# A change to a kernel

A Trainium2 kernel in raw Bass for eight cores. Each change is traced through the code before it is run; then its result is given, and at the end why.

## The inputs

From the reference program:

~~~python
D_MODEL = 2048
BATCH = 32
SEQ = 256
DEPTH = 2
DEC_BATCH = 4
DEC_SEQ = 1024
PAST_LEN = 256
GRID_W = 64
N_BRANCH = 4
BRANCH_W = D_MODEL // 2
QK_NOPE = 128
QK_ROPE = 64
V_HEAD = 128
N_HEADS = BRANCH_W // V_HEAD
Q_LORA = 512
KV_LORA = 256
ROPE_BASE = 10000.0
Q_BLOCK = 128
SHORT_K = 3
POOL_WINDOWS = (2, 4, 8, 16)
POOL_GROUPS = 4
POOL_GW = BRANCH_W // POOL_GROUPS
CONF_K = 31
EPS = 1e-6
SEG_SIZES = (Q_LORA, KV_LORA + QK_ROPE, BRANCH_W,
             BRANCH_W, BRANCH_W, BRANCH_W, BRANCH_W,
             BRANCH_W, BRANCH_W,
             2 * BRANCH_W, BRANCH_W,
             N_BRANCH * D_MODEL)
IN_COLS = Q_LORA + KV_LORA + QK_ROPE + 10 * BRANCH_W + N_BRANCH * D_MODEL
kernel_name = "hybrid_mla_conv_pool_conformer_diffusion_step"
def setup_inputs(seed: int = 0) -> dict:
    key = jax.random.key(seed)
    ks = jax.random.split(key, 26)
    f32 = jnp.float32
    nrm = lambda k, shape, s: jax.random.normal(k, shape, f32) * s
    D, W = D_MODEL, BRANCH_W
    return {
        'x_prompt': nrm(ks[0], (BATCH, SEQ, D), 1.0),
        'x_sample': nrm(ks[1], (DEC_BATCH, DEC_SEQ, D), 1.0),
        'cache_kv': nrm(ks[2], (DEC_BATCH, DEPTH, PAST_LEN, KV_LORA + QK_ROPE), 1.0),
        'c': nrm(ks[3], (DEC_BATCH, D), 1.0),
        'c_ctx': nrm(ks[4], (D,), 1.0),
        'w_ada': nrm(ks[5], (DEPTH, D, 3 * D), 0.5 * D ** -0.5),
        'b_ada': nrm(ks[6], (DEPTH, 3 * D), 0.02),
        'norm_w': 1.0 + nrm(ks[7], (DEPTH, D), 0.05),
        'w_in': nrm(ks[8], (DEPTH, D, IN_COLS), D ** -0.5),
        'q_norm_w': 1.0 + nrm(ks[9], (DEPTH, Q_LORA), 0.05),
        'w_qb': nrm(ks[10], (DEPTH, Q_LORA, N_HEADS * (QK_NOPE + QK_ROPE)), Q_LORA ** -0.5),
        'kv_norm_w': 1.0 + nrm(ks[11], (DEPTH, KV_LORA), 0.05),
        'w_kvb': nrm(ks[12], (DEPTH, KV_LORA, N_HEADS * (QK_NOPE + V_HEAD)), KV_LORA ** -0.5),
        'conv3_w': nrm(ks[13], (DEPTH, SHORT_K, W), SHORT_K ** -0.5),
        'conv3_b': nrm(ks[14], (DEPTH, W), 0.02),
        'pool_w': nrm(ks[15], (DEPTH, POOL_GROUPS, POOL_GW, POOL_GW), POOL_GW ** -0.5),
        'pool_scale': 1.0 + nrm(ks[16], (DEPTH, W), 0.05),
        'dw_w': nrm(ks[17], (DEPTH, CONF_K, W), CONF_K ** -0.5),
        'dw_b': nrm(ks[18], (DEPTH, W), 0.02),
        'cln_w': 1.0 + nrm(ks[19], (DEPTH, W), 0.05),
        'cln_b': nrm(ks[20], (DEPTH, W), 0.02),
        'w_bproj': nrm(ks[21], (DEPTH, N_BRANCH, W, D), W ** -0.5),
        'w_out': nrm(ks[22], (DEPTH, D, D), D ** -0.5),
        'final_norm_w': 1.0 + nrm(ks[23], (D,), 0.05),
    }
~~~

## The kernel

This version passes the check below. Parts that the changes do not touch are left out, as marked.

~~~python
import contextlib
import numpy as np
import concourse.bass as bass
import concourse.mybir as mybir
from concourse.bass_utils import run_bass_kernel_spmd
F32, BF16 = mybir.dt.float32, mybir.dt.bfloat16
AF = mybir.ActivationFunctionType
ALU = mybir.AluOpType
AX = mybir.AxisListType
D = 2048
W = 1024
T = 1024
# ... lines 13 to 55 left out
class Queue:
    def __init__(self, eng, sems):
        self.eng, self.sems = eng, sems
        self.cnt = [0] * len(sems)
        self.ev = [None] * len(sems)
# ... lines 61 to 73 left out
class Ctx:
    def __init__(self, nc, es):
# ... lines 76 to 79 left out
        self.dve = Eng(nc.vector, sem("s_dve"))
        self.pool = Eng(nc.gpsimd, sem("s_pool"))
        self.sp = Eng(nc.sync, sem("s_sp"))
        self.qs = Queue(self.sp, [sem(f"qs{i}") for i in range(16)])
        self.qg = Queue(self.pool, [sem(f"qg{i}") for i in range(16)])
        self.alt = 0
    def _deps(self, eng, reads, writes):
        need = {}
        def add(ev):
# ... lines 89 to 92 left out
        for t in reads:
            for ev in t.w.values():
                add(ev)
            if t.excl:
                for ev in t.r.values():
                    if ev.sem is not eng.sem:
                        add(ev)
        for t in writes:
            for ev in t.w.values():
                add(ev)
            for ev in t.r.values():
                add(ev)
        for ev in need.values():
            eng.wait(ev)
    def _commit(self, ev, reads, writes):
        k = id(ev.sem)
        for t in reads:
            t.r[k] = ev
        for t in writes:
            t.w = {k: ev}
            t.r = {}
    def op(self, eng, reads, writes, emit):
        reads, writes = _tl(reads), _tl(writes)
        self._deps(eng, reads, writes)
        ins = emit()
        eng.count += 1
        ins.then_inc(eng.sem, 1)
        self._commit(Ev(eng.sem, eng.count), reads, writes)
    def dma(self, q, out, in_, reads=(), writes=()):
        reads, writes = _tl(reads), _tl(writes)
        oap, iap = out, in_
        if isinstance(out, View):
            writes = writes + out.t
            oap = out.ap
        if isinstance(in_, View):
            reads = reads + in_.t
            iap = in_.ap
        self._deps(q.eng, reads, writes)
        s = q.n % len(q.sems)
        if q.ev[s] is not None:
            q.eng.wait(q.ev[s])
        q.cnt[s] += 16
        q.eng.h.dma_start(out=oap, in_=iap).then_inc(q.sems[s], 16)
        ev = Ev(q.sems[s], q.cnt[s])
        q.ev[s] = ev
        q.n += 1
        k = id(ev.sem)
        for t in reads:
            t.r[k] = ev
        for t in writes:
            t.w[k] = ev
            t.r = {}
    def dmas(self, q, pairs):
        reads = _tl([i for _, i in pairs])
        writes = _tl([o for o, _ in pairs])
        self._deps(q.eng, reads, writes)
        evs = []
        for o, i in pairs:
            s = q.n % len(q.sems)
            if q.ev[s] is not None:
                q.eng.wait(q.ev[s])
            q.cnt[s] += 16
            q.eng.h.dma_start(out=o.ap, in_=i.ap).then_inc(q.sems[s], 16)
            ev = Ev(q.sems[s], q.cnt[s])
# ... lines 157 to 159 left out
        for t in writes:
# ... lines 161 to 166 left out
    def mm(self, out, pairs, extra=None):
        reads = [p[0] for p in pairs] + [p[1] for p in pairs]
        n = len(pairs)
        def emit():
            ins = None
            for i, (l, r) in enumerate(pairs):
                ins = self.nc.tensor.matmul(out.ap, lhsT=l.ap, rhs=r.ap, start=(i == 0), stop=(i == n - 1))
            return ins
        self.op(self.pe, reads, [out], emit)
    def tr(self, out, in_, ident):
        self.op(self.pe, [in_, ident], [out], lambda: self.nc.tensor.transpose(out.ap, in_.ap, ident.ap))
    def trs(self, outs_ins, ident):
        def emit():
            ins = None
            for o, i in outs_ins:
                ins = self.nc.tensor.transpose(o.ap, i.ap, ident.ap)
            return ins
        self.op(self.pe, [i for _, i in outs_ins] + [ident], [o for o, _ in outs_ins], emit)
    def actf(self, out, in_, func, bias=None, scale=1.0, accum=None):
        reads = [in_]
        kw = {}
        if isinstance(bias, View):
            reads.append(bias)
            kw["bias"] = bias.ap
        elif bias is not None:
            kw["bias"] = bias
        if isinstance(scale, View):
            reads.append(scale)
            kw["scale"] = scale.ap
        else:
            kw["scale"] = scale
        writes = [out]
        if accum is not None:
            writes.append(accum)
            kw["accum_out"] = accum.ap
        self.op(self.act, reads, writes, lambda: self.nc.scalar.activation(out=out.ap, in_=in_.ap, func=func, **kw))
    def tt(self, out, a, b, op, eng=None):
        eng = eng or self.dve
        self.op(eng, [a, b], [out], lambda: eng.h.tensor_tensor(out=out.ap, in0=a.ap, in1=b.ap, op=op))
    def ts(self, out, a, s1, s2, op0, op1=None, eng=None):
        eng = eng or self.dve
        reads = [a]
# ... lines 209 to 218 left out
    def stt(self, out, a, s, b, op0, op1):
        reads = [a, b]
        sv = s
        if isinstance(s, View):
            reads.append(s)
            sv = s.ap
        self.op(self.dve, reads, [out], lambda: self.nc.vector.scalar_tensor_tensor(out=out.ap, in0=a.ap, scalar=sv, in1=b.ap, op0=op0, op1=op1))
    def copy(self, out, in_, scale=None):
        self.alt ^= 1
        if self.alt:
            self.actf(out, in_, AF.Copy, scale=(1.0 if scale is None else scale))
        elif scale is None:
            self.op(self.dve, [in_], [out], lambda: self.nc.vector.tensor_copy(out=out.ap, in_=in_.ap))
        else:
            self.ts(out, in_, scale, None, ALU.mult)
# ... lines 234 to 241 left out
        self.t = es.enter_context(nc.sbuf_tensor("arena", [128, self.ng * self.G], F32))
        self.gr = [TObj() for _ in range(self.ng)]
        self.free = [True] * self.ng
# ... lines 245 to 249 left out
    def alloc(self, nbytes, soft=False, weight=False, low=False):
        n = -(-nbytes // (self.G * 4))
        if n % 4 == 0 and (n > 4 or low):
            starts = range(0, self.ng - n + 1, 16 if n % 16 == 0 else 8 if n % 8 == 0 else 4)
        else:
            starts = range(self.ng - n, -1, -1)
        for g0 in starts:
            if all(self.free[g0:g0 + n]):
                for j in range(g0, g0 + n):
                    self.free[j] = False
                self.peak = max(self.peak, self.ng - sum(self.free))
                b = Buf(self, g0, n)
                b.weight = weight
                self.ws.note(n * self.G * 4, weight)
                return b
        if soft:
            return None
        raise RuntimeError(f"arena full: want {nbytes}, free {self.nfree()}")
# ... lines 268 to 275 left out
    def free(self):
        self.a.release(self)
    def v(self, dt, w0, w1, pattern=None, parts=128, p0=0, **kw):
        G = self.a.G
        base = self.g0 * G
        if dt == BF16:
            ap = self.a.t[p0:p0 + parts, base:base + self.n * G].bitcast(BF16)[:, w0:w1]
            f0, f1 = w0 // 2, (w1 + 1) // 2
        else:
            ap = self.a.t[p0:p0 + parts, base + w0:base + w1]
            f0, f1 = w0, w1
        if pattern:
            ap = ap.rearrange(pattern, **kw)
        ts = self.a.gr[self.g0 + f0 // G: self.g0 + (f1 - 1) // G + 1]
        return View(ap, ts)
class Chunked:
    def __init__(self, arena, dt, nch, n):
        self.dt, self.nch, self.n = dt, nch, n
        self.b = arena.alloc(nch * n * (2 if dt == BF16 else 4))
    def ch(self, c, t0=0, t1=None, parts=128, pattern=None, p0=0, **kw):
        t1 = self.n if t1 is None else t1
        return self.b.v(self.dt, c * self.n + t0, c * self.n + t1, pattern=pattern, parts=parts, p0=p0, **kw)
    def all(self, c0=0, c1=None, parts=128, p0=0):
        c1 = self.nch if c1 is None else c1
        return self.b.v(self.dt, c0 * self.n, c1 * self.n, pattern="p (c n) -> p c n", parts=parts, p0=p0, c=c1 - c0)
    def free(self):
        self.b.free()
class Chunks:
    def __init__(self, arena, dt, nch, n):
        self.arena, self.dt, self.nch, self.n = arena, dt, nch, n
        self.b = [None] * nch
    def ch(self, c, t0=0, t1=None, parts=128, p0=0, **kw):
        if self.b[c] is None:
            self.b[c] = self.arena.alloc(self.n * (2 if self.dt == BF16 else 4), low=True)
        t1 = self.n if t1 is None else t1
        return self.b[c].v(self.dt, t0, t1, parts=parts, p0=p0, **kw)
    def drop(self, c):
        if self.b[c] is not None:
            self.b[c].free()
            self.b[c] = None
    def free(self):
        for c in range(self.nch):
            self.drop(c)
class Fill:
# ... lines 320 to 328 left out
    def run(self, ns):
        self.owed += ns
        while self.owed > 0:
            cost = self.step()
            if cost is None:
                self.owed = 0.0
                return
            self.owed -= cost
# ... lines 337 to 339 left out
class Psum:
# ... lines 341 to 347 left out
    def alloc(self):
        b0 = self.ring[self.pos % len(self.ring)]
        self.pos = (self.pos + 1) % len(self.ring)
        return PB(self, b0, 1)
    def use(self, ring):
        self.ring, self.pos = list(ring), 0
class PB:
    def __init__(self, ps, b0, nb):
        self.ps, self.b0, self.nb = ps, b0, nb
    def v(self, n0=0, n1=512, parts=128, p0=0, dt=F32, pattern=None, **kw):
        base = self.b0 * 512
        if dt == BF16:
            ap = self.ps.t[p0:p0 + parts, base:base + self.nb * 512].bitcast(BF16)[:, n0:n1]
        else:
            ap = self.ps.t[p0:p0 + parts, base + n0:base + n1]
        if pattern:
            ap = ap.rearrange(pattern, **kw)
        return View(ap, self.ps.banks[self.b0:self.b0 + self.nb])
# ... lines 366 to 369 left out
    def v(self, *idx):
        ap = self.t[idx] if idx else self.t[:]
        return View(ap, [self.o])
# ... lines 373 to 395 left out
    def __init__(self, cx, arena, spec_of, plan=None):
        self.cx, self.arena, self.spec_of = cx, arena, spec_of
# ... lines 398 to 402 left out
        arena.ws = self
# ... lines 404 to 440 left out
def sub(v, ap):
    return View(ap, v.t)
class StopBuild(Exception):
    pass
def build_program(dbg=None, stop=None, plan=None):
    nc = bass.Bass("TRN2", target_bir_lowering=False)
    di = lambda n, s: nc.dram_tensor(n, s, F32, kind="ExternalInput").ap()
    do = lambda n, s: nc.dram_tensor(n, s, F32, kind="ExternalOutput").ap()
    TG = (1024, 512)
    xin = [di("x0", [TG[0], D]), di("x1", [TG[1], D])]
    cache = di("cache", [2, 256, 320])
    condT = di("condT", [128, 32])
# ... lines 453 to 460 stand in the diff
    w_out = di("w_out", [2, 4, 128, 16 * 512])
    pvec = di("pvec", [2, 128, NPV])
    dwt = di("dwt", [2, 128, 64 * 40])
    fnw = di("fnw", [1, D])
    consts = di("consts", [128, 512])
    rope = di("rope", [4, 64, T])
    invcs = [di("invc0", [4, TG[0]]), di("invc1", [4, TG[1]])]
    kmask = di("kmask", [4, 1280])
    flag = di("flag", [128, 1])
    selrow_h = di("selrow_h", [2, 256])
    qsel = di("qsel", [4, 1024])
    youts = [do("y0", [TG[0], D]), do("y1", [TG[1], D])]
    kv_os = [do("kv_o0", [4, 2, 256, 320]), do("kv_o1", [2, 2, 256, 320])]
    scr = [[nc.dram_tensor(f"scr{l}_{g}", [TG[g], D], F32, kind="Internal").ap() for g in range(2)] for l in range(2)]
    dbg_out = {}
    with contextlib.ExitStack() as es:
        cx = Ctx(nc, es)
        ps = Psum(nc, es)
        st = Stats(nc, es)
        cst = Small(nc, es, "cst", [128, 512], F32)
        identb = Small(nc, es, "identb", [128, 128], BF16)
# ... lines 482 to 494 left out
        arena = Arena(nc, es, (nfree - 2048) // 4)
        def spec_of(key):
            kind, l = key[0], key[1]
            flat = lambda ap, k: ap.rearrange("p (k n) -> p k n", k=k)
            if kind == "ada":
                return flat(w_ada[l, key[2]][:, key[3] * 2048:(key[3] + 1) * 2048], 4), 4, 512
# ... lines 501 to 513 stand in the diff
                return flat(pool_w[l], 8), 8, 256
            if kind == "bp":
                j, i = key[3], key[4]
                return flat(w_bproj[l, i * 16 + j], 8), 8, 128
            if kind == "wout":
                h_ = key[4]
                return flat(w_out[l, key[3]][:, h_ * 2048:(h_ + 1) * 2048], 4), 4, 512
# ... lines 521 to 523 left out
        ones = sub(cst.v(), cst.t[:, 128:256])
        ident2 = sub(cst.v(), cst.t[0:2, 0:2])
        cx.dma(cx.qs, cst.v(), consts)
        for l in range(2):
            cx.dma(cx.qs, pvs[l].v(), pvec[l])
        cx.dma(cx.qs, cond_f.v(), condT)
        cx.memset(epsT.v(), EPS)
        cx.memset(epsQ.v(), EPS * 192.0)
        for l in range(2):
            cx.ts(halves[l].v(), sub(pvs[l].v(), pvs[l].t[:, PV["pscale"]:PV["pscale"] + 8]), 0.5, None, ALU.mult)
        cx.dma(cx.qs, flagT.v(), flag)
# ... lines 535 to 547 left out
        def run_ada(l):
# ... lines 549 to 562 left out
            def columns(nb, br):
                brv = br.v(F32, 0, 512, parts=2)
                pt = ps.alloc()
# ... lines 566 to 570 left out
            for nb in range(12):
# ... lines 572 to 574 left out
                wq = [ws.next(("ada", l, nb, q_), look=8) for q_ in range(4)]
# ... lines 576 to 598 left out
        MM = 215.0
# ... lines 600 to 605 left out
        def modulate(l, g, k, out, in_, on_act):
            cnd = g
            amod, shiftT = amods[l], shiftTs[l]
            a_ = sub(amod.v(), amod.t[:, cnd * 16 + k:cnd * 16 + k + 1])
# ... lines 610 to 614 left out
        def start_N(ada):
            T, NT = TG[0], TG[0] // 128
            hT = Chunks(arena, BF16, 16, T)
# ... lines 618 to 624 left out
            for tt in range(NT):
# ... lines 626 to 629 left out
                for kq in range(4):
# ... lines 631 to 633 left out
                    dv = xT.all(kq * 4, kq * 4 + 4)
# ... lines 635 to 643 left out
        def phaseN(l, g, xsrc, xsrc_t):
            T = TG[g]
            NT = T // 128
            NB, NX = 2, 2 if (l, g) == (1, 1) else 4
            hT = Chunks(arena, BF16, 16, T)
# ... lines 649 to 686 left out
        def run_group(l, g, hT, xsrc, xsrc_t, ydst, ydst_t, kvdst, tick, pre_o, tick_o):
            GEN = (g == 0)
            T = TG[g]
            NH, NT = T // 512, T // 128
# ... lines 691 to 693 left out
            KOFF = 256 if GEN else 0
# ... lines 695 to 700 left out
            SL = lambda th: (th * 512, th * 512 + 512)
            def proj(wv, M, th):
                pb = ps.alloc()
                cx.mm(pb.v(0, 512, parts=M),
                      [(sub(wv, wv.ap[:, k, 0:M]), hT.ch(k, th * 512, th * 512 + 512)) for k in range(16)])
                return pb
# ... lines 707 to 715 left out
            def halo(buf):
                if not GEN:
                    return
                v = buf.v(F32, 0, nseq * WP, pattern="p (s l) -> p s l", s=nseq)
                cx.ts(sub(v, v.ap[:, 0:nseq - 1, PAD + L:PAD + L + PAD]), sub(v, v.ap[:, 1:nseq, PAD:PAD + PAD]), flagT.v(), None, ALU.mult)
                cx.ts(sub(v, v.ap[:, 1:nseq, 0:PAD]), sub(v, v.ap[:, 0:nseq - 1, L:L + PAD]), flagT.v(), None, ALU.mult)
# ... lines 722 to 725 left out
            def low(name, c, dst):
                wb, wv = ws.next(("win", l, g, name, c))
                for th in range(NH):
                    pb = proj(wv, 128, th)
                    cx.copy(dst.ch(c, *SL(th)), pb.v())
                wb.free()
            qa = Chunks(arena, F32, 4, T)
            ckv = Chunks(arena, F32, 2, T)
            kpf = Chunked(arena, F32, 1, T)
# ... lines 735 to 770 stand in the diff
                        sqs = []
                        for c in range(nch):
# ... lines 773 to 781 stand in the diff
                        for sq in sqs:
                            sq.free()
                        yield
                        cx.recip(rv, rv)
                        for c in range(nch):
# ... lines 787 to 789 left out
                def ap_q(c, th, rv):
                    cx.stt(qn.ch(c, *SL(th)), qa.ch(c, *SL(th)), pcol("qnw", c), rv, ALU.mult, ALU.mult)
                ckn = Chunks(arena, F32, 2, T)
                def ap_kv(c, th, rv):
                    cx.stt(ckn.ch(c, *SL(th)), ckv.ch(c, *SL(th)), pcol("kvnw", c), rv, ALU.mult, ALU.mult)
                    cx.actf(ckb.ch(c, KOFF + th * 512, KOFF + th * 512 + 512), ckn.ch(c, *SL(th)), AF.Copy)
                yield from rms(qa, 4, 192.0 / 512, epsQ, ap_q)
                qa.free()
                yield from rms(ckv, 2, 1.0 / 256, epsT, ap_kv)
                ckv.free()
                for th in range(NH):
                    dst = kpT.ch(0, KOFF + th * 512, KOFF + th * 512 + 512, parts=64)
                    kf = kpf.ch(0, *SL(th), parts=64)
# ... lines 803 to 818 stand in the diff
                        cx.memset(sub(cvs[i], cvs[i].ap[:, 320:384]), 0.0)
                        cx.dma(cx.qs, sub(cvs[i], cvs[i].ap[:, 0:320]), cache[l, i * 128:(i + 1) * 128, :])
                    yield
                    for i in range(2):
                        pb = ps.alloc()
                        cx.trs([(pb.v(j * 128, j * 128 + 128), sub(cvs[i], cvs[i].ap[:, j * 128:j * 128 + 128])) for j in range(3)], ident)
                        for j in range(2):
                            cx.copy(ckb.ch(j, i * 128, i * 128 + 128), pb.v(j * 128, j * 128 + 128))
                        cx.copy(kpT.ch(0, i * 128, i * 128 + 128, parts=64), pb.v(256, 384, parts=64))
                        cbs[i].free()
                    yield
                for tt in range(NT):
                    pb = ps.alloc()
                    cx.trs([(pb.v(0, 128), ckn.ch(0, tt * 128, tt * 128 + 128)),
                            (pb.v(128, 256), ckn.ch(1, tt * 128, tt * 128 + 128))], ident)
                    cx.tr(pb.v(256, 320), kpf.ch(0, tt * 128, tt * 128 + 128, parts=64), sub(ident, ident.ap[0:64, 0:64]))
                    ob = arena.alloc(320 * 4)
                    cx.copy(ob.v(F32, 0, 320), pb.v(0, 320))
                    s_, r_ = tt // 2, (tt % 2) * 128
                    cx.dma(cx.qs, kvdst[s_, l, r_:r_ + 128, :], ob.v(F32, 0, 320), writes=[kv_t])
                    ob.free()
                    if tt % 2 == 1:
                        yield
                ckn.free()
                kpf.free()
# ... lines 844 to 850 stand in the diff
            ups = [arena.alloc(8 * NM * 2) for _ in range(2)]
            for b_ in ups:
                cx.memset(b_.v(BF16, 0, 8 * NM), 0.0)
            upps = [arena.alloc(8 * NM * 2) for _ in range(2)]
            vpp = arena.alloc(8 * NX * 4)
# ... lines 856 to 858 left out
            cx.dma(cx.qs, tabs[0].v(F32, 0, 320), dwt[l][:, 0:320])
            def phv(buf):
                return buf.v(BF16, 0, 8 * NM, pattern="p (h s m) -> p h s m", h=8, s=nseq)
# ... lines 862 to 865 left out
            def d_stage1(c):
# ... lines 867 to 869 left out
                if c < 7:
                    cx.dma(cx.qs, tabs[(c + 1) % 2].v(F32, 0, 320), dwt[l][:, (c + 1) * 320:(c + 2) * 320])
                wb, wv = ws.next(("win", l, g, "glub", c))
# ... lines 873 to 878 left out
                wb, wv = ws.next(("win", l, g, "glua", c))
# ... lines 880 to 901 left out
                wb, wv = ws.next(("win", l, g, "gd", c))
                for th in range(NH):
                    pb = proj(wv, 128, th)
                    cx.actf(yD.ch(c, *SL(th)), pb.v(), AF.Silu)
                wb.free()
                next(side_gen, None)
            def d_stage2(c):
                wt, upp = wts[c % 2], upps[c % 2]
                BB = 512 // NX
                for b0 in range(0, 8, BB):
                    acc = ps.alloc()
                    for b in range(b0, b0 + BB):
                        uv = upp.v(BF16, b * NM, b * NM + NM, pattern="p (s m) -> p s m", s=nseq)
                        cx.mm(acc.v((b - b0) * NX, (b - b0 + 1) * NX, pattern="p (s m) -> p s m", s=nseq),
                              [(wt.v(BF16, (b * 5 + d) * 128, (b * 5 + d + 1) * 128), sub(uv, uv.ap[:, :, d:d + 32])) for d in range(5)])
                    bias = sub(pv.v(), pv.t[:, PV["dwb"] + c * 8 + b0:PV["dwb"] + c * 8 + b0 + BB].unsqueeze(2).broadcast_to([128, BB, NX]))
                    cx.tt(vpp.v(F32, b0 * NX, (b0 + BB) * NX, pattern="p (b x) -> p b x", b=BB),
                          acc.v(pattern="p (b x) -> p b x", b=BB), bias, ALU.add)
                vs, vt_ = v_scr[g][c % 2]
                cx.dma(cx.qs, vs.rearrange("(b p x) -> p b x", b=8, p=128), vpp.v(F32, 0, 8 * NX, pattern="p (b x) -> p b x", b=8), writes=[vt_])
                cx.dma(cx.qs, vv.ch(c), vs.rearrange("(c x) -> c x", c=128), reads=[vt_])
            def half(view, th):
                return sub(view, view.ap.rearrange("p (h x) -> p h x", h=8)[:, :, th * 64:th * 64 + 64])
# ... lines 925 to 931 stand in the diff
                    d_stage1(c + 1)
                d_stage2(c)
                if c > 0:
                    d_sq(c - 1)
            d_sq(7)
            for u_ in ups + upps + wts + tabs + [vpp]:
                u_.free()
            for _ in side_gen:
                pass
            def ln():
# ... lines 942 to 959 stand in the diff
                for c in range(8):
                    for th, (_, _, mean, rstd) in enumerate(state):
                        t1 = arena.alloc(2048)
                        tv1 = t1.v(F32, 0, 512)
                        cx.tt(h8(tv1), half(vv.ch(c), th), h8(mean), ALU.subtract)
                        cx.tt(tv1, tv1, rstd, ALU.mult)
                        cx.actf(tv1, tv1, AF.Silu, bias=pcol("clnb", c), scale=pcol("clnw", c))
                        yd = sub(yD.ch(c), yD.ch(c, *SL(th)).ap.rearrange("p (x h) -> p x h", h=8))
                        cx.tt(yd, sub(tv1, tv1.ap.rearrange("p (h x) -> p x h", h=8)), yd, ALU.mult)
                        t1.free()
                        yield
                    vv.drop(c)
# ... lines 972 to 975 left out
            yA = Chunks(arena, BF16, 8, T)
            yB = Chunks(arena, BF16, 8, T)
            yC = Chunks(arena, BF16, 8, T)
            def gen_ga():
                for c in range(8):
                    wb, wv = ws.next(("win", l, g, "ga", c))
# ... lines 982 to 997 left out
            def gen_b():
# ... lines 999 to 1001 left out
                def front(c):
                    cxp = cxps[c % 2]
                    cgs = [arena.alloc(2048) for _ in range(NH)]
                    wb, wv = ws.next(("win", l, g, "cg", c))
# ... lines 1006 to 1011 left out
                    wb, wv = ws.next(("win", l, g, "xc", c))
# ... lines 1013 to 1025 left out
                def back(c):
                    wb, wv = ws.next(("win", l, g, "bg", c))
# ... lines 1028 to 1034 left out
                    wb, wv = ws.next(("win", l, g, "gb", c))
# ... lines 1036 to 1053 left out
            def gen_c():
# ... lines 1055 to 1060 left out
                def xp(c):
                    wb, wv = ws.next(("win", l, g, "xp", c))
# ... lines 1063 to 1068 left out
                def gc(c):
                    wb, wv = ws.next(("win", l, g, "gc", c))
# ... lines 1071 to 1078 left out
                def stage2(c, icb):
# ... lines 1080 to 1083 left out
                    cur, oth, half = bufB, bufC, 1
# ... lines 1085 to 1107 left out
                for gi in range(4):
                    yield from xp(gi * 2)
                    if gi > 0:
                        flush()
                        stage3(gi - 1)
                        yield 4 * NH * MM
# ... lines 1114 to 1124 left out
                for b_ in bufAs + gsets + [bufB, bufC, pw_b, icb, pooled]:
                    b_.free()
                yield 4 * NH * MM
            fill = Fill([gen_ga(), gen_b(), gen_c()])
            Lk = 1280 if GEN else 256
            nkt = Lk // 128
            NQ = 1 if GEN else 2
            QB = 4 if GEN else 2
# ... lines 1133 to 1172 stand in the diff
            wkv_b, wkv = ws.next(("wkvb", l, g))
            kTn = Chunks(arena, BF16, 8, LK)
            for h in range(8):
                k0 = 0
                while k0 < LK:
                    n = min(512, LK - k0)
                    pb = ps.alloc()
                    cx.mm(pb.v(0, n), [(sub(wkv, wkv.ap[:, c, h * 256:h * 256 + 128]), ckb.ch(c, k0, k0 + n)) for c in range(2)])
                    cx.copy(kTn.ch(h, k0, k0 + n), pb.v(0, n))
                    k0 += n
                next(ln_gen, None)
            NKT = LK // 128
            Vt = Chunks(arena, BF16, NKT, 1024)
            vch = lambda hv_, kt, a0, a1: Vt.ch(hv_ * (NKT // 2) + kt // 2, (kt % 2) * 512 + a0, (kt % 2) * 512 + a1)
            wkv4 = wkv.ap.rearrange("p c (h t d) -> p c h t d", h=8, t=2)
            for kt in range(NKT):
                for hv_ in range(2):
                    pb = ps.alloc()
                    cx.mm(pb.v(0, 512, pattern="p (h d) -> p h d", h=4),
                          [(ckb.ch(c, kt * 128, kt * 128 + 128), sub(wkv, wkv4[:, c, hv_ * 4:hv_ * 4 + 4, 1, :])) for c in range(2)])
                    cx.copy(vch(hv_, kt, 0, 512), pb.v())
                next(ln_gen, None)
            wkv_b.free()
            ckb.free()
            for _ in ln_gen:
                pass
            while fill.gens and len(fill.gens) == 3:
                fill.step()
            items = [(0, 0, h, q) for h in range(8) for q in range(8)] if GEN else [(s * 256, s * 256, h, 0) for s in range(nseq) for h in range(8)]
            n_it = len(items)
            GRP = QB // NQ
            ps.use([5, 6, 7] if GEN else [3, 4, 5, 6, 7])
            Ss = [PB(ps, 0, 3)] if GEN else [PB(ps, 0, 1), PB(ps, 1, 1)]
            PTB = (3, 4) if GEN else (2,)
            per = (48 * NH * 16 + 16 * NH) * MM / n_it
            state = {}
            def stage_s(i):
                qbase, kb0, h, b0 = items[i]
                S = Ss[i % len(Ss)]
                for q in range(NQ):
                    q0 = qbase + (b0 + q) * 128
                    k0 = 0
                    while k0 < Lk:
                        n = min(512, Lk - k0)
                        o = q * Lk + k0
                        cx.mm(S.v(o, o + n), [(qTn.ch(h, q0, q0 + 128), kTn.ch(h, kb0 + k0, kb0 + k0 + n)),
                                              (qTp.ch(h, q0, q0 + 128, parts=68), kpT.ch(0, kb0 + k0, kb0 + k0 + n, parts=68))])
                        k0 += n
                if qbase + (b0 + NQ) * 128 == T:
                    for x_ in (qTn, qTp, kTn):
                        x_.drop(h)
            def stage_x(i):
                P = Pb[i % 2].v(BF16, 0, NQ * Lk)
                S = Ss[i % len(Ss)]
                if NQ == 1:
                    nmx, rsum = st.get(), st.get()
                    cx.op(cx.dve, [S.v(0, Lk)], [nmx], lambda: nc.vector.tensor_reduce(
                        out=nmx.ap, in_=S.v(0, Lk).ap, axis=AX.X, op=ALU.max, negate=True))
                    cx.actf(P, S.v(0, Lk), AF.Exp, bias=nmx, accum=rsum)
                else:
                    nmx, rsum = st.get2(), st.get2()
                    cx.op(cx.dve, [S.v(0, NQ * Lk)], [nmx], lambda: nc.vector.tensor_reduce(
                        out=nmx.ap, in_=S.v(0, NQ * Lk, pattern="p (q k) -> p q k", q=NQ).ap, axis=AX.X, op=ALU.max, negate=True))
                    for q in range(NQ):
                        cx.actf(sub(P, P.ap[:, q * Lk:(q + 1) * Lk]), S.v(q * Lk, (q + 1) * Lk), AF.Exp,
                                bias=sub(nmx, nmx.ap[:, q:q + 1]), accum=sub(rsum, rsum.ap[:, q:q + 1]))
                state[i] = (P, rsum)
            def stage_n(i):
                P, rsum = state[i]
                cx.recip(rsum, rsum)
                for q in range(NQ):
                    Pq = sub(P, P.ap[:, q * Lk:(q + 1) * Lk])
                    cx.ts(Pq, Pq, sub(rsum, rsum.ap[:, q:q + 1]), None, ALU.mult)
            def stage_t(i):
                P, _ = state.pop(i)
                qi = i % GRP
                for k8 in range(0, nkt, 8):
                    n8 = min(8, nkt - k8)
                    pt = PB(ps, PTB[k8 // 8], 1)
                    cx.trs([(pt.v((j * NQ + q) * 128, (j * NQ + q + 1) * 128, dt=BF16), sub(P, P.ap[:, q * Lk + (k8 + j) * 128:q * Lk + (k8 + j + 1) * 128]))
                            for j in range(n8) for q in range(NQ)], identb.v())
                    ptv = pt.v(0, n8 * NQ * 128, dt=BF16, pattern="p (k q) -> p k q", k=n8)
                    dstv = PTb.all(k8, k8 + n8)
                    dst = sub(dstv, dstv.ap[:, :, qi * NQ * 128:(qi + 1) * NQ * 128])
                    if k8 == 0:
                        cx.actf(dst, ptv, AF.Copy)
                    else:
                        cx.op(cx.dve, [ptv], [dst], lambda: nc.vector.tensor_copy(out=dst.ap, in_=ptv.ap))
            def stage_v(i):
                qbase, kb0, h, b0 = items[i]
                nq = QB * 128
                t0 = qbase + (b0 + NQ - QB) * 128
                po = ps.alloc()
                cx.mm(po.v(0, nq), [(vch(h // 4, kb0 // 128 + kt, (h % 4) * 128, (h % 4) * 128 + 128), PTb.ch(kt, 0, nq)) for kt in range(nkt)])
                cx.tt(yA.ch(h, t0, t0 + nq), po.v(0, nq), yA.ch(h, t0, t0 + nq), ALU.mult)
                if h == 3 and t0 + nq == T:
                    for kt in range(NKT // 2):
                        Vt.drop(kt)
            stage_s(0)
            for i in range(n_it):
                stage_x(i)
                fill.run(0.6 * per)
                stage_n(i)
                fill.run(0.4 * per)
                if i >= 1 and i % GRP == 0:
                    stage_v(i - 1)
                if i + 1 < n_it:
                    stage_s(i + 1)
                stage_t(i)
            fill.run(2 * 16 * MM)
            stage_v(n_it - 1)
            for b_ in Pb + [PTb, qTn, qTp, kpT, kTn, Vt]:
                b_.free()
            fill.drain()
            ps.use(range(8))
            ys = [yA, yB, yC, yD]
            if not GEN:
                pre_o()
            mg = Chunks(arena, BF16, 16, T)
            for j in range(16):
                mg.ch(j)
            for j in range(16):
# ... lines 1295 to 1297 left out
                for th in range(NH):
                    sl = (th * 512, th * 512 + 512)
                    pbufs = []
                    for i in range(4):
                        (gb_, gw), (bb_, bw) = wl[i]
                        pg = proj(gw, 128, th)
                        po = ps.alloc()
                        cx.mm(po.v(), [(sub(bw, bw.ap[:, c, :]), ys[i].ch(c, *sl)) for c in range(8)])
# ... lines 1306 to 1393 left out
        try:
            ada0, ada1 = run_ada(0), run_ada(1)
            hT = start_N(ada0)
            order = [(0, 0), (0, 1), (1, 0), (1, 1)]
            for idx, (l, g) in enumerate(order):
# ... lines 1399 to 1414 left out
                src, src_t = srcs(l, g)
                dst = scr[0][g] if l == 0 else youts[g]
                run_group(l, g, hT, src, src_t, dst, scr_t[0][g], kv_os[g], tick, pre_o, tick_o)
                if "gen" in nxt:
                    drain(nxt["gen"])
                    hT = nxt["hT"]
# ... lines 1421 to 1443 left out
        one, zero = np.ones((64, n), np.float32), np.zeros((64, n), np.float32)
# ... lines 1445 to 1475 left out
def _pvec(norm_w, q_norm_w, kv_norm_w, conv3_w, conv3_b, pool_scale, dw_w, dw_b, cln_w, cln_b):
    out = np.zeros((2, 128, NPV), np.float32)
    fm = lambda v: np.ascontiguousarray(v.reshape(-1, 128).T)
    for l in range(2):
# ... lines 1480 to 1483 left out
        o[:, PV["c3w"]:PV["c3w"] + 24] = conv3_w[l].reshape(3, 8, 128).transpose(2, 1, 0).reshape(128, 24)
        o[:, PV["c3b"]:PV["c3b"] + 8] = fm(conv3_b[l])
        o[:, PV["pscale"]:PV["pscale"] + 8] = fm(pool_scale[l])
        o[:, PV["dwb"]:PV["dwb"] + 64] = np.repeat(dw_b[l].reshape(64, 16).T, 8, axis=0)
# ... lines 1488 to 1490 left out
def _phases(dw_w):
    out = np.zeros((2, 16, 8, 64, 5, 8), np.float32)
    for l in range(2):
        w = dw_w[l].reshape(31, 64, 16)
        for ph in range(8):
            for dm in range(5):
                for po in range(8):
                    k = 8 * (dm - 2) + ph - po + 15
                    if 0 <= k < 31:
                        out[l, :, ph, :, dm, po] = w[k].T
    return np.ascontiguousarray(out.reshape(2, 128, 64 * 40))
# ... lines 1502 to 1514 stand in the diff
           conv3_w, conv3_b, pool_w, pool_scale, dw_w, dw_b, cln_w, cln_b, w_bproj, w_out, final_norm_w, _dbg=None, _stop=None, _ncores=8):
    A = lambda v: np.ascontiguousarray(np.asarray(v, dtype=np.float32))
    x_prompt, x_sample, cache_kv, c, c_ctx = map(A, (x_prompt, x_sample, cache_kv, c, c_ctx))
    key = (tuple(sorted(_dbg)) if _dbg else None, _stop)
    if key not in _CACHE:
# ... lines 1520 to 1529 left out
    shared = dict(**_weights(*map(A, (w_ada, w_in, w_qb, w_kvb, pool_w, w_bproj, w_out))), b_ada=A(b_ada),
                  dwt=_phases(A(dw_w)), pvec=_pvec(*map(A, (norm_w, q_norm_w, kv_norm_w, conv3_w, conv3_b, pool_scale, dw_w, dw_b, cln_w, cln_b))),
                  fnw=A(final_norm_w).reshape(1, D), consts=consts, selrow_h=sel, invc1=_invc(256, 512), qsel=qsel)
# ... lines 1533 to 1576 left out
~~~

## The check

Each version is built for the chip and then run in the instruction-level simulator with its race detector on. The run must end, and the outputs must be finite and agree with the reference within bounds. A version can fail by a data race, a semaphore race, a deadlock, NaN or inf, wrong values, a read of memory that it has not written, or a refusal by the build. The simulator fills memory that was never written with NaN and refuses most reads of bytes that still belong to an earlier tile.

## Change 1, to the kernel above

~~~diff
--- before.py
+++ after.py
@@ -453,8 +453,8 @@
     w_ada = di("w_ada", [2, 12, 128, 16 * 512])
     b_ada = di("b_ada", [2, 3 * D])
     w_in = di("w_in", [2, NBLK, 128, 16 * 128])
-    w_kpe = di("w_kpe", [2, 128, 16 * 64])
-    w_qb = di("w_qb", [2, 128, 4 * 1536])
+    w_kpe = di("w_kpe", [2, 128, 16 * 128])
+    w_qb = di("w_qb", [2, 128, 4 * 2048])
     w_kvb = di("w_kvb", [2, 128, 2 * 2048])
     pool_w = di("pool_w", [2, 128, 8 * 256])
     w_bproj = di("w_bproj", [2, 64, 128, 8 * 128])
@@ -501,13 +501,13 @@
             if kind == "win":
                 name = key[3]
                 if name == "kpe":
-                    return flat(w_kpe[l], 16), 16, 64
+                    return flat(w_kpe[l], 16), 16, 128
                 if name == "mg":
                     j, i = key[4], key[5]
                     return flat(w_in[l, WBLK["mg"] + i * 16 + j], 16), 16, 128
                 return flat(w_in[l, WBLK[name] + key[4]], 16), 16, 128
             if kind == "wqb":
-                return flat(w_qb[l], 4), 4, 1536
+                return flat(w_qb[l], 4), 4, 2048
             if kind == "wkvb":
                 return flat(w_kvb[l], 2), 2, 2048
             if kind == "poolw":
@@ -735,36 +735,32 @@
             for c in range(4):
                 low("qa", c, qa)
             wb, wv = ws.next(("win", l, g, "kpe"))
-            if GEN:
-                kps = Chunked(arena, F32, 1, T)
-                ksw_b = arena.alloc(16 * 64 * 2)
-                ksw = ksw_b.v(BF16, 0, 16 * 64, pattern="p (k d) -> p k d", k=16)
-                for blk, srcb in ((0, 16), (16, 0), (32, 48), (48, 32)):
-                    cx.op(cx.dve, [wv], [ksw], lambda blk=blk, srcb=srcb: nc.vector.tensor_copy(
-                        out=ksw.ap[:, :, blk:blk + 16], in_=wv.ap[:, :, srcb:srcb + 16]))
+            KP = 128 if GEN else 64
             for th in range(NH):
-                pb = proj(wv, 64, th)
-                cx.actf(kpf.ch(0, *SL(th), parts=64), pb.v(0, 512, parts=64), AF.Copy)
+                pb = proj(wv, KP, th)
+                cx.actf(kpf.ch(0, *SL(th), parts=KP), pb.v(0, 512, parts=KP), AF.Copy)
+            wb.free()
             for c in range(2):
                 low("ckv", c, ckv)
-            if GEN:
-                for th in range(NH):
-                    pb = ps.alloc()
-                    cx.mm(pb.v(0, 512, parts=64), [(sub(ksw, ksw.ap[:, k, :]), hT.ch(k, th * 512, th * 512 + 512)) for k in range(16)])
-                    cx.copy(kps.ch(0, *SL(th), parts=64), pb.v(0, 512, parts=64))
-                ksw_b.free()
-            wb.free()
             qn = Chunks(arena, BF16, 4, T)
             ckb = Chunked(arena, BF16, 2, LK)
             kpT = Chunked(arena, BF16, 1, LK)
             if GEN:
                 cx.dma(cx.qg, kpT.ch(0, p0=64, parts=4), kmask)
-                rp = arena.alloc(2 * T * 4)
-                rpv = [rp.v(F32, i * T, (i + 1) * T, parts=64) for i in range(2)]
-                for i in range(2):
-                    cx.dma(cx.qs, rpv[i], rope[2 + i])
+                rp = arena.alloc(T * 4)
+                rpv = rp.v(F32, 0, T)
+                cx.dma(cx.qs, rpv, rope[2:4].rearrange("a p t -> (a p) t"))
             else:
                 cx.memset(kpT.all(p0=64, parts=4), 0.0)
+            def rot(dst, src, th):
+                t1, t2 = arena.alloc(2048), arena.alloc(2048)
+                a_, b_ = t1.v(F32, 0, 512, parts=64), t2.v(F32, 0, 512, parts=64)
+                cs = rpv.ap[:, th * 512:th * 512 + 512]
+                cx.tt(a_, sub(src, src.ap[0:64, :]), sub(rpv, cs[0:64, :]), ALU.mult)
+                cx.tt(b_, sub(src, src.ap[64:128, :]), sub(rpv, cs[64:128, :]), ALU.mult)
+                cx.tt(dst, a_, b_, ALU.add)
+                t1.free()
+                t2.free()
             def side():
                 def rms(src, nch, scale, eps, apply):
                     for th in range(NH):
@@ -773,9 +769,11 @@
                             sq = arena.alloc(2048)
                             cx.actf(sq.v(F32, 0, 512), src.ch(c, *SL(th)), AF.Square)
                             sqs.append(sq)
+                        for sq in sqs[1:]:
+                            cx.tt(sqs[0].v(F32, 0, 512), sqs[0].v(F32, 0, 512), sq.v(F32, 0, 512), ALU.add)
                         yield
                         pb = ps.alloc()
-                        cx.mm(pb.v(), [(ones, sq.v(F32, 0, 512)) for sq in sqs])
+                        cx.mm(pb.v(), [(ones, sqs[0].v(F32, 0, 512))])
                         rb = arena.alloc(2048)
                         rv = rb.v(F32, 0, 512)
                         cx.actf(rv, pb.v(), AF.Sqrt, bias=eps.v(), scale=scale)
@@ -803,16 +801,9 @@
                     if not GEN:
                         cx.op(cx.dve, [kf], [dst], lambda: nc.vector.tensor_copy(out=dst.ap, in_=kf.ap))
                     else:
-                        kw = kps.ch(0, *SL(th), parts=64)
-                        t1 = arena.alloc(2048)
-                        tv = t1.v(F32, 0, 512, parts=64)
-                        cx.tt(tv, kf, sub(rpv[0], rpv[0].ap[:, th * 512:th * 512 + 512]), ALU.mult)
-                        cx.tt(kw, kw, sub(rpv[1], rpv[1].ap[:, th * 512:th * 512 + 512]), ALU.mult)
-                        cx.tt(dst, tv, kw, ALU.add)
-                        t1.free()
+                        rot(dst, kpf.ch(0, *SL(th)), th)
                     yield
                 if GEN:
-                    kps.free()
                     cbs = [arena.alloc(384 * 4) for _ in range(2)]
                     cvs = [b_.v(F32, 0, 384) for b_ in cbs]
                     for i in range(2):
@@ -844,7 +835,7 @@
             side_gen = side()
             yD = Chunks(arena, BF16, 8, T)
             vv = Chunks(arena, F32, 8, T)
-            vq = Chunks(arena, F32, 8, T)
+            sv, sq = Chunks(arena, F32, 1, T), Chunks(arena, F32, 1, T)
             SM = 36
             NM = nseq * SM
             NX = nseq * 32
@@ -925,7 +916,14 @@
             def h8(view):
                 return sub(view, view.ap.rearrange("p (h x) -> p h x", h=8))
             def d_sq(c):
-                cx.actf(vq.ch(c), vv.ch(c), AF.Square)
+                if c == 0:
+                    cx.actf(sq.ch(0), vv.ch(0), AF.Square)
+                    return
+                t1 = arena.alloc(T * 4)
+                cx.actf(t1.v(F32, 0, T), vv.ch(c), AF.Square)
+                cx.tt(sv.ch(0), vv.ch(0) if c == 1 else sv.ch(0), vv.ch(c), ALU.add)
+                cx.tt(sq.ch(0), sq.ch(0), t1.v(F32, 0, T), ALU.add)
+                t1.free()
             d_stage1(0)
             for c in range(8):
                 if c + 1 < 8:
@@ -942,18 +940,19 @@
                 state = []
                 for th in range(NH):
                     p1 = ps.alloc()
-                    cx.mm(h8(p1.v()), [(ones, half(vv.ch(c), th)) for c in range(8)])
+                    cx.mm(h8(p1.v()), [(ones, half(sv.ch(0), th))])
                     mb, rb = arena.alloc(2048), arena.alloc(2048)
                     mean, rstd = mb.v(F32, 0, 512), rb.v(F32, 0, 512)
                     cx.actf(mean, p1.v(), AF.Copy, scale=1.0 / W)
                     p2 = ps.alloc()
-                    cx.mm(h8(p2.v()), [(ones, half(vq.ch(c), th)) for c in range(8)])
+                    cx.mm(h8(p2.v()), [(ones, half(sq.ch(0), th))])
                     cx.tt(rstd, mean, mean, ALU.mult)
                     cx.stt(rstd, p2.v(), 1.0 / W, rstd, ALU.mult, ALU.subtract)
                     cx.actf(rstd, rstd, AF.Sqrt, bias=epsT.v(), scale=1.0)
                     state.append((mb, rb, mean, rstd))
                     yield
-                vq.free()
+                sv.free()
+                sq.free()
                 for _, _, _, rstd in state:
                     cx.recip(rstd, rstd)
                 yield
@@ -1133,40 +1132,26 @@
             wqb_b, wq = ws.next(("wqb", l, g))
             qTn = Chunks(arena, BF16, 8, T)
             qTp = Chunks(arena, BF16, 8, T)
-            if GEN:
-                wsw_b = arena.alloc(4 * 8 * 64 * 2)
-                wsw = wsw_b.v(BF16, 0, 4 * 512, pattern="p (c h d) -> p c h d", c=4, h=8)
-                wq4 = wq.ap.rearrange("p c (h d) -> p c h d", h=8)
-                for blk, srcb in ((0, 16), (16, 0), (32, 48), (48, 32)):
-                    cx.op(cx.dve, [wq], [wsw], lambda blk=blk, srcb=srcb: nc.vector.tensor_copy(
-                        out=wsw.ap[:, :, :, blk:blk + 16], in_=wq4[:, :, :, 128 + srcb:128 + srcb + 16]))
             for h in range(8):
                 cx.dma(cx.qg, qTp.ch(h, p0=64, parts=4), qsel[:, 0:T])
                 for th in range(NH):
                     sl = slice(th * 512, th * 512 + 512)
                     pb = ps.alloc()
-                    cx.mm(pb.v(), [(sub(wq, wq.ap[:, c, h * 192:h * 192 + 128]), qn.ch(c, *SL(th))) for c in range(4)])
+                    cx.mm(pb.v(), [(sub(wq, wq.ap[:, c, h * 256:h * 256 + 128]), qn.ch(c, *SL(th))) for c in range(4)])
                     cx.actf(qTn.ch(h, *SL(th)), pb.v(), AF.Copy)
                     pb2 = ps.alloc()
-                    cx.mm(pb2.v(0, 512, parts=64), [(sub(wq, wq.ap[:, c, h * 192 + 128:h * 192 + 192]), qn.ch(c, *SL(th))) for c in range(4)])
+                    KP = 128 if GEN else 64
+                    cx.mm(pb2.v(0, 512, parts=KP), [(sub(wq, wq.ap[:, c, h * 256 + 128:h * 256 + 128 + KP]), qn.ch(c, *SL(th))) for c in range(4)])
                     if not GEN:
                         cx.op(cx.dve, [pb2.v()], [qTp.ch(h, *SL(th), parts=64)],
                               lambda h=h, th=th, pb2=pb2: nc.vector.tensor_copy(out=qTp.ch(h, *SL(th), parts=64).ap, in_=pb2.v(0, 512, parts=64).ap))
                     else:
-                        pb3 = ps.alloc()
-                        cx.mm(pb3.v(0, 512, parts=64), [(sub(wsw, wsw.ap[:, c, h, :]), qn.ch(c, *SL(th))) for c in range(4)])
-                        t1, t2 = arena.alloc(2048), arena.alloc(2048)
-                        cx.tt(t1.v(F32, 0, 512, parts=64), pb2.v(0, 512, parts=64), sub(rpv[0], rpv[0].ap[:, sl]), ALU.mult)
-                        cx.tt(t2.v(F32, 0, 512, parts=64), pb3.v(0, 512, parts=64), sub(rpv[1], rpv[1].ap[:, sl]), ALU.mult)
-                        cx.tt(qTp.ch(h, *SL(th), parts=64), t1.v(F32, 0, 512, parts=64), t2.v(F32, 0, 512, parts=64), ALU.add)
-                        t1.free()
-                        t2.free()
+                        rot(qTp.ch(h, *SL(th), parts=64), pb2.v(), th)
                     fill.run(16 * MM)
                     next(ln_gen, None)
             qn.free()
             wqb_b.free()
             if GEN:
-                wsw_b.free()
                 rp.free()
             Pb = [arena.alloc(NQ * Lk * 2) for _ in range(2)]
             PTb = Chunked(arena, BF16, nkt, QB * 128)
@@ -1502,13 +1487,18 @@
 def _cols(w, n):
     l, r, c = w.shape
     return np.ascontiguousarray(w.reshape(l, r // 128, 128, c // n, n).transpose(0, 3, 2, 1, 4)).reshape(l, c // n, 128, (r // 128) * n)
+def _swapped(w):
+    return np.concatenate([w, w[..., 16:32], w[..., 0:16], w[..., 48:64], w[..., 32:48]], axis=-1)
+def _heads(w):
+    w = w.reshape(2, 512, 8, 192)
+    return np.concatenate([w[..., :128], _swapped(w[..., 128:])], axis=-1).reshape(2, 512, 2048)
 def _rows(w):
     l, r, c = w.shape
     return np.ascontiguousarray(w.reshape(l, r // 128, 128, c).transpose(0, 2, 1, 3)).reshape(l, 128, (r // 128) * c)
 def _weights(w_ada, w_in, w_qb, w_kvb, pool_w, w_bproj, w_out):
     k0, k1 = SEG["kpe"], SEG["ga"]
     return dict(w_ada=_cols(w_ada, 512), w_in=np.concatenate([_cols(w_in[:, :, :k0], 128), _cols(w_in[:, :, k1:], 128)], axis=1),
-                w_kpe=_rows(w_in[:, :, k0:k1]), w_qb=_rows(w_qb), w_kvb=_rows(w_kvb), pool_w=_rows(pool_w.reshape(2, 1024, 256)),
+                w_kpe=_rows(_swapped(w_in[:, :, k0:k1])), w_qb=_rows(_heads(w_qb)), w_kvb=_rows(w_kvb), pool_w=_rows(pool_w.reshape(2, 1024, 256)),
                 w_bproj=_cols(w_bproj.reshape(8, W, D), 128).reshape(2, 64, 128, 1024), w_out=_cols(w_out, 512))
 _CACHE = {}
 def kernel(x_prompt, x_sample, cache_kv, c, c_ctx, w_ada, b_ada, norm_w, w_in, q_norm_w, w_qb, kv_norm_w, w_kvb,
~~~

### Trace

1. The diff, hunk by hunk.
- a. DRAM shapes: `w_kpe` becomes 16*128 columns, `w_qb` 4*2048.
- b. `spec_of`: "kpe" gives (16, 128), "wqb" gives (4, 2048).
- c. kpe projection: `kps` and `ksw` go; M = `KP` (128 or 64); `wb.free()` moves ahead of the ckv projections; `rp` is one [128, T] tile; new `rot` with scratch `t1`, `t2`.
- d. `rms`: squares are summed on VectorE into `sqs[0]`, then one matmul.
- e. `side`: `rot(dst, kpf.ch(0, ...), th)`; `kps.free()` goes.
- f. `vq` (8 chunks) becomes `sv`, `sq` (one chunk each).
- g. `d_sq`: running sums into `sv`, `sq`.
- h. `ln`: one matmul each for `p1`, `p2`; frees `sv`, `sq`.
- i. q projection: head stride 256; `wsw`, `pb3` go; `rot` reads `pb2`.
- j. Host: `_swapped`, `_heads`.

2. Host layout (a, b, j). Old copy: block (0,16) put source 16:32 at 0:16, (16,0) put 0:16 at 16:32, (32,48) put 48:64 at 32:48, (48,32) put 32:48 at 48:64. `_swapped` appends 16:32, 0:16, 48:64, 32:48, the same order. Head h holds nope at h*256..+128, rope at +128..+192, swapped at +192..+256; h = 7 ends at 2048. `_rows` of (2, 512, 2048) gives (2, 128, 8192) = 4*2048, and of (2, 2048, 128) gives 16*128. Both agree with the declarations.

3. kpe projection (c). With GEN, `proj(wv, 128, th)` fills one bank, 128 partitions by 512; partitions 0-63 hold kpe, 64-127 the swapped copy. `kpf` is 4096 bytes per partition on all 128 partitions, so the wider copy stays inside it. The kv output reads `kpf.ch(0, ..., parts=64)`, still the plain kpe. Without GEN, `wv.ap[:, k, 0:64]` picks the plain columns. Is the early `wb.free()` safe? The matmuls are recorded by `t.r[k] = ev` on the granules, and the next writer waits through `for ev in t.r.values(): add(ev)`. The removed block carried waits only for its own operations.

4. Table load (c). `rope[2:4]` is [2, 64, 1024]; "(a p) t" merges strides 65536 and 1024, and 64*1024 = 65536, so row r steps 1024. Partitions 0-63 get `rope[2]`, 64-127 get `rope[3]`, the old `rpv[0]` and `rpv[1]`. The module T and `TG[0]` are both 1024. The DMA is recorded by `t.w[k] = ev`, and `rot` lists `sub(rpv, ...)` as a read, so it waits for the full 16.

5. `rot` operands from `side` (c, e). First `tt`: inputs `kpf` 0-63 and `rpv` 0-63, output 0-63. Second `tt`: inputs `src.ap[64:128, :]` and `cs[64:128, :]`, output `b_` at partitions 0-63. Is that legal? The Trainium skill, "VectorE: DVE Perf Modes", says the back end refuses `tensor_tensor` when the start partitions of its SBUF inputs differ, and that the hang needs two SBUF inputs in different quadrants. Both inputs start at 64; the output is not in that comparison. The same page's model of held instructions keeps input and output start quadrants apart, so a different output start is a form it provides for. The Trainium skill does not say whether a 64-partition shift is limited. The third `tt` adds `a_` and `b_`, both at 0. Value: kpe*rope[2] + swapped*rope[3], as before.

6. Order inside `rot`. All three run on VectorE. The third reads `a_` and `b_`; `for ev in t.w.values(): add(ev)` has no same-engine exception, that filter stands only in the `t.excl` branch. The bodies of `add` and `Eng.wait` are left out. `dst` in `kpT` shares granules with the `kmask` DMA at partitions 64-67; the write waits on it through `t.w`. On th = 1 the scratch may reuse freed granules, and `t.r` holds the third `tt`.

7. `rms` (d). nch = 4: `sqs[0] += sqs[1]`, `[2]`, `[3]`; nch = 2: one add. Each add reads the ScalarE Square event and the previous add. The matmul reads `sqs[0]` after the last. `for sq in sqs: sq.free()` follows. Does `sq` here clash with the new outer `sq`? It is assigned inside `rms`, so it is local there.

8. The outer name `sq` (f, g). The old `d_sq` stood directly after `h8` and had one line, shown in full. The printed enclosing lines bind `sq` only once. Parts of `d_stage1` are left out; a binding inside that function would be local.

9. `d_sq` by hand. Loop c = 1 calls `d_sq(0)` after `d_stage2(1)`: `sq = vv0²`, `sv` untouched. `d_sq(1)`: `sv = vv0 + vv1`, `sq += vv1²`; this is the first write of `sv`, with no read of it. `d_sq(4)`: `sv += vv4`. `d_sq(7)` after `d_stage2(7)` ends both sums over 0..7. Every `vv.ch(c)` was written by the DMA at the end of `d_stage2(c)`, and `vv.drop(0)` comes only in `ln`. `Chunks.ch` allocates at first use: in `cx.tt(sv.ch(0), ...)` the output argument allocates once and is reused. For T = 512, 2048 bytes per chunk are fully written.

10. `ln` (h). ones·(Σc vv) equals Σc ones·vv, since `half` picks the same columns of every chunk. Operands stay fp32, and `start=(i == 0)` with one pair clears the bank's `has_written` bits. `sv.free()` and `sq.free()` follow the th loop, after both matmuls are recorded.

11. q projection (i). GEN: lhsT columns h*256+128..+256, M = 128, output all of bank `pb2`. `rot` reads PSUM 0-63 with SBUF 0-63, then PSUM 64-127 with SBUF 64-127. The Trainium skill, "PSUM — Partial Sum Buffer", allows VectorE one tensor input from PSUM; each `tt` has one. `src.t` is the bank object, so both reads wait for the matmul, and the next matmul into that bank waits on `t.r`. `qTp` partitions 64-67 come from the `qsel` DMA, and the write to 0-63 waits on it. Without GEN, 64 partitions are written and `parts=64` copied. `rp.free()` stays after this loop; `side_gen` was drained earlier. Dropping `pb3` shifts the ring of `ps.alloc()`, but `pb2` is consumed before `fill.run`.

12. Space. `wqb` grows from 12288 to 16384 bytes in bf16, while `wsw` (4096) goes for GEN; kpe weight grows 2048 while `ksw` (2048), `kps` (4096) and half of `rp` (4096) go; `vq` (32768) becomes 8192 plus 4096 scratch. Granule size and the weight stream are left out, so the total cannot be formed. GEN, the larger group, does not grow; 16384 matches the `wkvb` size.

13. Weighing. No fault follows from the printed lines. The riskiest new access is the second `tt` of `rot`, reading partitions 64-127 and writing 0-63; `sub(rpv, cs[64:128, :])` gives both inputs the same start, which meets the stated rule. A refusal of the shifted output or arena fragmentation remains possible, neither shown. The version should pass.

Verdict before the run: it passes the check (chance of passing: 80 in 100).

### Result

The version passed the check. It also gave the right result on a Trainium2 chip.

## Why change 1 passed

A near version failed with a data race:

~~~text
RaceCondition: Serialization hazard (Vector (DVE) instruction with SBUF inputs in different quadrants then Vector (DVE) read through the second SBUF read interface): the earlier instruction is DVE instruction #173 and engine DVE is only synchronized with DVE instructions through #172 when the current instruction issues; the earlier instruction's two SBUF tensor inputs start in different quadrants (groups of 32 partitions), the current one has two SBUF tensor inputs or may run in a two-port perf mode (trn2: and reads a quadrant of the earlier one's second input), and the engine does not wait until it is empty before any instruction after the earlier one, the current one included: it can hang. [cut]
~~~

From that version to this one (the hunks that bear on the fault; 5 others are left out):

~~~diff
--- before.py
+++ after.py
@@ -756,4 +753,13 @@
             else:
                 cx.memset(kpT.all(p0=64, parts=4), 0.0)
+            def rot(dst, src, th):
+                t1, t2 = arena.alloc(2048), arena.alloc(2048)
+                a_, b_ = t1.v(F32, 0, 512, parts=64), t2.v(F32, 0, 512, parts=64)
+                cs = rpv.ap[:, th * 512:th * 512 + 512]
+                cx.tt(a_, sub(src, src.ap[0:64, :]), sub(rpv, cs[0:64, :]), ALU.mult)
+                cx.tt(b_, sub(src, src.ap[64:128, :]), sub(rpv, cs[64:128, :]), ALU.mult)
+                cx.tt(dst, a_, b_, ALU.add)
+                t1.free()
+                t2.free()
             def side():
                 def rms(src, nch, scale, eps, apply):
@@ -796,9 +802,5 @@
                         cx.op(cx.dve, [kf], [dst], lambda: nc.vector.tensor_copy(out=dst.ap, in_=kf.ap))
                     else:
-                        t1 = arena.alloc(2048)
-                        tv = t1.v(F32, 0, 512)
-                        cx.tt(tv, kpf.ch(0, *SL(th)), sub(rpv, rpv.ap[:, th * 512:th * 512 + 512]), ALU.mult)
-                        cx.tt(dst, sub(tv, tv.ap[0:64, :]), sub(tv, tv.ap[64:128, :]), ALU.add)
-                        t1.free()
+                        rot(dst, kpf.ch(0, *SL(th)), th)
                     yield
                 if GEN:
@@ -1145,9 +1147,5 @@
                               lambda h=h, th=th, pb2=pb2: nc.vector.tensor_copy(out=qTp.ch(h, *SL(th), parts=64).ap, in_=pb2.v(0, 512, parts=64).ap))
                     else:
-                        t1 = arena.alloc(2048)
-                        tv = t1.v(F32, 0, 512)
-                        cx.tt(tv, pb2.v(), sub(rpv, rpv.ap[:, sl]), ALU.mult)
-                        cx.tt(qTp.ch(h, *SL(th), parts=64), sub(tv, tv.ap[0:64, :]), sub(tv, tv.ap[64:128, :]), ALU.add)
-                        t1.free()
+                        rot(qTp.ch(h, *SL(th), parts=64), pb2.v(), th)
                     fill.run(16 * MM)
                     next(ln_gen, None)
~~~

The riskiest place is the RoPE sum, now that the plain and swapped rows sit in partitions 0-63 and 64-127 of one tile. The Trainium skill, "VectorE: DVE Perf Modes", states the rule: a VectorE instruction whose two SBUF inputs start in different quadrants can hang with a later, unwaited one that reads a quadrant of its second input through the second read interface.

`rot` never issues such an instruction. Its second multiply takes `src.ap[64:128, :]` and `cs[64:128, :]`, both starting at 64, and shifts only the output, `b_`, down to partition 0. `cx.tt(dst, a_, b_, ALU.add)` then has both inputs at 0.

The near version multiplied all 128 partitions into `tv` and added `sub(tv, tv.ap[0:64, :])` to `sub(tv, tv.ap[64:128, :])`, with starts 0 and 64. That is the form the message describes. DVE instruction #173 is likely that add in `side`, the first of its two sites. The later instruction is not named; `_deps` waits on shared granules, so an unrelated one gets no wait on the add.

The page also says that the back end refuses such a `tensor_tensor` (NCC_IBIR297). The message printed is the race detector's, and whether the build makes that test is not shown. No chip run of the near version is shown.

The trace in hindsight. Step 5 decided it: both inputs of the second `tt` start at 64, and only the output moves. Step 11 matched the starts for `pb2` too, though there each multiply has only one SBUF input, so the rule on two SBUF inputs does not reach it.

Step 12 is false in "16384 matches the `wkvb` size": `wkvb` is 2 × 2048 elements, 8192 bytes in bf16, half of the new `wqb`.

The build, the simulator pass and the chip run settle both doubts of step 13. The output shifted by 64 partitions is accepted and gives right values, and the arena holds.

Step 6 rested on the left-out `add` and `Eng.wait`, step 8 on left-out lines of `run_group` itself, and step 12 on the left-out granule size and weight stream.

To carry over. When a change stacks two operands in the partition halves of one tile and combines them on VectorE, check that both SBUF inputs of every `tensor_tensor` start at the same partition. Here the shift from 64 to 0 was carried by an output, which passed the check and ran right on the chip.
